# A change to a kernel

A Trainium2 kernel in Tile for eight cores. Each change is traced through the code before it is run; then its result is given, and at the end why.

## The inputs

From the reference program:

~~~python
D_MODEL = 1024
BATCH = 1
SEQ = 2048
DEPTH = 1
CTX_LEN = 256
GRID_W = 64
ROPE_THETA = 10000.0
Q_BLOCK = 128
LN_EPS = 1e-5
RMS_EPS = 1e-6
SUBLN_EPS = 1e-5
MLA_HEADS = 8
MLA_NOPE = 64
MLA_ROPE = 32
MLA_V = 64
MLA_Q_LORA = 384
MLA_KV_LORA = 256
MLA_WIDTH = MLA_HEADS * MLA_V
MLA_SCALE = (MLA_NOPE + MLA_ROPE) ** -0.5
DIFF_HEADS = 4
DIFF_HD = 64
DIFF_WIDTH = DIFF_HEADS * 2 * DIFF_HD
DIFF_SCALE = DIFF_HD ** -0.5
IN_SPLITS = (
    MLA_Q_LORA,
    MLA_KV_LORA,
    MLA_ROPE,
    MLA_WIDTH,
    DIFF_WIDTH,
    DIFF_WIDTH,
    DIFF_WIDTH,
    DIFF_WIDTH,
    2 * D_MODEL,
)
N_IN = sum(IN_SPLITS)
IN_OFFSETS = tuple(int(o) for o in np.cumsum(IN_SPLITS)[:-1])
ALPHA = (2 * DEPTH) ** 0.25
BETA = (8 * DEPTH) ** -0.25
kernel_name = "hybrid_mla_diffattn_dit_layer"
_drawn_inputs = setup_float32
def setup_float32(seed: int = 0) -> dict:
    key = jax.random.key(0)
    ks = jax.random.split(key, 20)
    nrm = lambda k, shape, s: jax.random.normal(k, shape, jnp.float32) * s
    L, D = DEPTH, D_MODEL
    return {
        "x": nrm(ks[0], (BATCH, SEQ, D), 1.0),
        "c": nrm(ks[1], (BATCH, D), 1.0),
        "ctx": nrm(ks[2], (BATCH, CTX_LEN, D), 1.0),
        "c_ctx": nrm(ks[3], (D,), 1.0),
        "w_mod": nrm(ks[4], (L, D, 3 * D), 0.5 * D ** -0.5),
        "b_mod": nrm(ks[5], (L, 3 * D), 0.01),
        "w_in": nrm(ks[6], (L, D, N_IN), D ** -0.5),
        "mla_q_norm": 1.0 + nrm(ks[7], (L, MLA_Q_LORA), 0.01),
        "mla_kv_norm": 1.0 + nrm(ks[8], (L, MLA_KV_LORA), 0.01),
        "w_uq": nrm(ks[9], (L, MLA_Q_LORA, MLA_HEADS * (MLA_NOPE + MLA_ROPE)), MLA_Q_LORA ** -0.5),
        "w_ukv": nrm(ks[10], (L, MLA_KV_LORA, MLA_HEADS * (MLA_NOPE + MLA_V)), MLA_KV_LORA ** -0.5),
        "diff_lambda": nrm(ks[11], (L, 4, DIFF_HD), 0.1),
        "diff_subln": 1.0 + nrm(ks[12], (L, 2 * DIFF_HD), 0.01),
        "w_oa": nrm(ks[13], (L, MLA_WIDTH, D), BETA * MLA_WIDTH ** -0.5),
        "w_ob": nrm(ks[14], (L, DIFF_WIDTH, D), BETA * DIFF_WIDTH ** -0.5),
        "w_out": nrm(ks[15], (L, D, D), BETA * D ** -0.5),
        "ln_g": 1.0 + nrm(ks[16], (L, D), 0.01),
        "ln_b": nrm(ks[17], (L, D), 0.01),
    }
def setup_float32(seed=0):
    import zlib
    import numpy as np
    out = dict(_drawn_inputs(seed))
    spreads = {}
    factors = {'ctx': 8.0,
     'c_ctx': 8.0,
     'b_mod': 8.0,
     'mla_q_norm': 8.0,
     'mla_kv_norm': 8.0,
     'w_uq': 8.0,
     'w_ukv': 6.794,
     'diff_lambda': 8.0,
     'diff_subln': 64.0,
     'w_oa': 6.748,
     'ln_g': 31.871,
     'ln_b': 32.84,
     'w_ob': 3.148}
    for name, (base, spread) in spreads.items():
        noise = np.random.default_rng([zlib.crc32(name.encode()), seed]).standard_normal(out[name].shape)
        drawn = base * np.exp(spread * noise) if base else spread * noise
        out[name] = __import__('jax').numpy.asarray(drawn.astype(out[name].dtype))
    for name, factor in factors.items():
        out[name] = (out[name] * factor).astype(out[name].dtype)
    return out
def setup_inputs():
    return {k: jnp.asarray(v).astype(jnp.bfloat16) for k, v in setup_float32(0).items()}
~~~

## The kernel

This version passes the check below. Parts that the changes do not touch are left out, as marked.

~~~python
import numpy as np
from contextlib import ExitStack
from concourse import mybir
import concourse.bass as bass
from concourse.kernels.custom_comms.mesh import tile_mesh_allgather_device, tile_mesh_alltoall_device
F32 = mybir.dt.float32
R32 = mybir.dt.float32r
BF = mybir.dt.bfloat16
ACT = mybir.ActivationFunctionType
ALU = mybir.AluOpType
AX = mybir.AxisListType
ALL = ("core_a", "core_b", "hbm")
GROUPS = [list(range(8))]
MLA_SCALE = 96.0 ** -0.5
DIFF_SCALE = 64.0 ** -0.5
ALPHA = 2.0 ** 0.25
def input_shard_spec():
    return {
        "x": (None, ALL, None),
        "w_mod": (None, None, ALL),
        "b_mod": (None, ALL),
    }
def _rope_rows(d_dim, half, tok):
    inv = 10000.0 ** (-np.arange(half, dtype=np.float64) / half)
    pos = [tok // 64, tok % 64]
    ang = np.zeros((d_dim, len(tok)))
    for d in range(d_dim):
        ang[d] = pos[d // (2 * half)] * inv[d % half]
    return np.cos(ang), np.sin(ang)
def _rope_perm(d_dim, half):
    p = np.zeros((d_dim, d_dim))
    for d in range(d_dim):
        if d % (2 * half) < half:
            p[d + half, d] = -1.0
        else:
            p[d - half, d] = 1.0
    return p
def kernel(tc, ins, outs):
# ... lines 39 to 43 left out
    for r in range(8):
# ... lines 45 to 47 left out
        td.append(np.tile(np.stack([cd, sd], 1)[:, :, None, :], (2, 1, 2, 1)))
        tq.append(np.tile(np.stack([cq_, sq_], 1), (4, 1, 1)))
# ... lines 50 to 55 left out
    cst_d = nc.inline_tensor(cst.astype(bf16), name="cst_d")
    w_in = ins["w_in"][0].rearrange("(k p) n -> p k n", p=128)
    E = mybir.EngineType
    with ExitStack() as st:
        per = st.enter_context(tc.sbuf_pool(name="per", bufs=1, side="left"))
        wgp = st.enter_context(tc.sbuf_pool(name="wgp", bufs=3, side="left"))
        wk = st.enter_context(tc.sbuf_pool(name="wk", bufs=2, side="left"))
        PE_ = tc.sbuf_pool(name="pe", bufs=1, side="right")
        pe = PE_.__enter__()
        WS = tc.sbuf_pool(name="wsm", bufs=3, side="right")
        wsm = WS.__enter__()
        PA = tc.sbuf_pool(name="pa", bufs=1, side="right")
        pa_ = PA.__enter__()
        PG = tc.psum_pool(name="psg0", bufs=8)
        psg0 = PG.__enter__()
        gen_pool = [psg0]
        st.enter_context(tc.manual_schedule(engines={E.PE, E.DVE, E.Activation, E.Pool, E.SP}))
        U = lambda f, *a: (lambda: f(*a))
        def gen(shape, dtype=F32, name="g"):
            return gen_pool[0].tile(shape, dtype, name=name, tag="g")
        def aux(shape, dtype=F32, name="x"):
            return psx.tile(shape, dtype, name=name, tag="x")
        def wtile(n, name="wg"):
            return wgp.tile([128, 8, n], BF, name=name, tag="wg")
        def stile(shape, name):
            return wsm.tile(shape, BF, name=name, tag="ws")
        def hold(t, src):
            nc.vector.tensor_copy(t, src)
        cin = per.tile([128, 2, 8], BF, name="cin")
        nc.sync.dma_start(out=cin[:, 0, :], in_=ins["c"][0].rearrange("(p k) -> p k", k=8))
        nc.sync.dma_start(out=cin[:, 1, :], in_=ins["c_ctx"].rearrange("(p k) -> p k", k=8))
        bm = per.tile([1, 384], BF, name="bm")
        nc.sync.dma_start(out=bm[:], in_=ins["b_mod"][0:1, :])
        wm = stile([128, 8, 384], "wm")
        nc.scalar.dma_start(out=wm[:], in_=ins["w_mod"][0].rearrange("(p k) n -> p k n", k=8))
        xo = per.tile([128, 2, 1024], BF, name="xo")
        nc.sync.dma_start(out=xo[:], in_=ins["x"][0].rearrange("(i p) d -> p i d", p=128))
        cstb = per.tile([128, 3, 128], BF, name="cstb")
        nc.sync.dma_start(out=cstb[:], in_=cst_d[:, :, :])
        idb, prd = cstb[:, 0, :], cstb[:, 1, :]
        co = pa_.tile([128, 2, 1024], BF, name="co")
        nc.sync.dma_start(out=co[:], in_=ins["ctx"][0].rearrange("(i p) d -> p i d", p=128))
        QTd = per.tile([128, 2176], BF, name="QTd")
        KTd = per.tile([128, 2304], BF, name="KTd")
        Vd = per.tile([128, 18, 129], BF, name="Vd")
        QT = per.tile([128, 2048], R32, name="QT")
        KT = per.tile([128, 2304], R32, name="KT")
        Vm = per.tile([128, 18, 65], BF, name="Vm")
        onf = pe.tile([128, 256], F32, name="onf")
        nc.gpsimd.memset(onf[:], 1.0)
        one4 = per.tile([1, 2, 2], BF, name="one4")
        nc.vector.memset(one4[:], 0.0)
        nc.vector.memset(one4[:, :, 0:1], 1.0)
        onesb = per.tile([128, 128], BF, name="onesb")
# ... lines 110 to 116 left out
        ones = pe.tile([128, 2], R32, name="ones")
        nc.vector.tensor_copy(ones[:], onf[:, 0:2])
        th = per.tile([128, 2, 8], F32, name="th")
        nc.scalar.activation(th[:], cin[:], ACT.Tanh, scale=0.5)
        s2 = per.tile([128, 2, 8], F32, name="s2")
        nc.vector.scalar_tensor_tensor(s2[:], th[:], 1.0, cin[:], op0=ALU.add, op1=ALU.mult)
        nc.vector.tensor_scalar(s2[:], s2[:], 0.5, None, op0=ALU.mult)
        sc = per.tile([128, 8, 2, 2], BF, name="sc")
        nc.vector.tensor_copy(sc[:, :, :, 0], s2[:].rearrange("p v k -> p k v"))
        nc.vector.tensor_tensor(sc[:, :, :, 1], s2[:].rearrange("p v k -> p k v"), sc[:, :, :, 0], op=ALU.subtract)
        for j in range(9):
            nc.scalar.copy(KT[96:128, j * 256:(j + 1) * 256], onf[96:128, :])
        for j in range(4):
            nc.scalar.activation(QT[96:128, j * 256:(j + 1) * 256], onf[96:128, :], ACT.Copy, scale=0.0)
        pm = gen([128, 3, 2, 2])
        for j in range(3):
            for k in range(8):
                nc.tensor.matmul(pm[:, j].rearrange("p v h -> p (v h)"), wm[:, k, j * 128:(j + 1) * 128], sc[:, k].rearrange("p v h -> p (v h)"), start=(k == 0), stop=False)
            nc.tensor.matmul(pm[:, j].rearrange("p v h -> p (v h)"), bm[0:1, j * 128:(j + 1) * 128], one4[:].rearrange("p v h -> p (v h)"), start=False, stop=True)
        m6 = per.tile([128, 3, 2], F32, name="m6")
        nc.vector.tensor_reduce(m6[:], pm[:], axis=AX.X, op=ALU.add)
        mod8 = per.tile([128, 8, 6], F32, name="mod8")
        tile_mesh_allgather_device(tc, mod8[:], m6[:].rearrange("p j v -> p (j v)"), "R p f -> S p R f", replica_groups=GROUPS)
        pid = nc.sync.partition_id()
        pid_act = nc.scalar.partition_id()
        src = m6[0:1, 0, 0:1]
        qnb = pe.tile([128, 5], BF, name="qnb")
        wc1 = stile([128, 8, 288], "wc1")
        wc2 = stile([128, 8, 384], "wc2")
        tabd = pe.tile([128, 2, 2, 256], BF, name="tabd")
        tabq = pe.tile([128, 2, 256], F32, name="tabq")
        wdk, wdq, wdv = wtile(512, "wdk"), wtile(512, "wdq"), wtile(512, "wdv")
        wukv = stile([128, 2, 8, 128], "wukv")
        wukvR = pe.tile([128, 2, 1024], R32, name="wukvR")
        wuqR = pe.tile([128, 3, 768], R32, name="wuqR")
        wcr = pe.tile([128, 2, 128], R32, name="wcr")
        for t in (wc1[0:1, 0, 0:1], qnb[0:1, 0:1], wc2[0:1, 0, 0:1], wdk[0:1, 0, 0:1], tabd[0:1, 0, 0, 0:1], wdq[0:1, 0, 0:1], tabq[0:1, 0, 0:1], wdv[0:1, 0, 0:1]):
            hold(t, src)
        nc.sync.dma_start(out=wc1[:], in_=w_in[:, :, 384:672])
        nc.sync.dma_start(out=qnb[:, 0:3], in_=ins["mla_q_norm"][0].rearrange("(k p) -> p k", p=128))
        nc.sync.dma_start(out=qnb[:, 3:5], in_=ins["mla_kv_norm"][0].rearrange("(k p) -> p k", p=128))
        nc.sync.dma_start(out=wc2[:], in_=w_in[:, :, 0:384])
        nc.sync.dma_start(out=wdk[:], in_=w_in[:, :, 1696:2208])
        nc.sync.dma_start(out=tabd[:], in_=tab_d[bass.ds(pid, 1)].rearrange("o d c b t -> (o d) c b t"))
        nc.sync.dma_start(out=wdq[:], in_=w_in[:, :, 1184:1696])
        nc.sync.dma_start(out=tabq[:], in_=tab_q[bass.ds(pid, 1)].rearrange("o d c t -> (o d) c t"))
        nc.sync.dma_start(out=wukv[:].rearrange("p k h n -> p k (h n)"), in_=ins["w_ukv"][0].rearrange("(k p) n -> p k n", p=128))
        wuq = stile([128, 3, 8, 96], "wuq")
        nc.sync.dma_start(out=wuq[:].rearrange("p k h n -> p k (h n)"), in_=ins["w_uq"][0].rearrange("(k p) n -> p k n", p=128))
        nc.sync.dma_start(out=wdv[:], in_=w_in[:, :, 2208:2720])
        idf = per.tile([128, 128], F32, name="idf")
        nc.vector.tensor_copy(idf[:], idb)
        idr = per.tile([128, 128], R32, name="idr")
        nc.vector.tensor_copy(idr[:], idb)
        prq = pe.tile([128, 128], R32, name="prq")
        nc.vector.tensor_copy(prq[:], cstb[:, 2, :])
        xT = pa_.tile([128, 2, 8, 128], BF, name="xT")
        cT = pa_.tile([128, 2, 8, 128], BF, name="cT")
# ... lines 175 to 180 left out
        for p in range(2):
            pt = gen([128, 8, 128], BF)
            for k in range(8):
                nc.tensor.transpose(pt[:, k, :], co[:, p, k * 128:(k + 1) * 128], idb)
            pts_c.append(pt)
        mod = per.tile([128, 24, 2], F32, name="mod")
        nc.vector.tensor_copy(mod[:].rearrange("p b v -> p (b v)"), mod8[:].rearrange("p r s -> p (r s)"))
        nc.vector.tensor_scalar(mod[:, 8:16, :], mod[:, 8:16, :], 1.0, None, op0=ALU.add)
        for p in range(2):
            nc.vector.tensor_copy(cT[:, p], pts_c[p][:])
        wcR = pa_.tile([128, 8, 672], R32, name="wcR")
        hr = pa_.tile([128, 8, 512], R32, name="hr")
        hball = per.tile([128, 8, 512], BF, name="hball")
# ... lines 194 to 203 left out
        craw = pa_.tile([128, 2, 512], F32, name="craw")
# ... lines 205 to 211 left out
        for t in range(2):
            csq = wk.tile([128, 512], R32, name="csq", tag="w1")
# ... lines 214 to 216 left out
        kraw = pa_.tile([128, 256], R32, name="kraw")
# ... lines 218 to 222 left out
        qn = pe.tile([128, 5], F32, name="qn")
        nc.vector.tensor_copy(qn[:], qnb[:])
        cqR = pe.tile([128, 3, 256], R32, name="cqR")
        csqq = []
        for t in range(3):
# ... lines 228 to 230 left out
            csq = wk.tile([128, 256], R32, name="csq", tag=("w2", "w2", "w3")[t])
# ... lines 232 to 242 left out
        ka = pa_.tile([128, 256], F32, name="ka")
        kb = pa_.tile([128, 256], F32, name="kb")
        krs = pe.tile([128, 256], R32, name="krs")
# ... lines 246 to 260 left out
        def rsqrt(*a):
            for f in rsqrt_steps(*a):
                f()
        sK = pe.tile([64, 8, 256], BF, name="sK")
        sQ = pe.tile([64, 8, 256], BF, name="sQ")
        sV = pe.tile([128, 8, 2, 129], BF, name="sV")
        sMV = pe.tile([128, 8, 2, 65], BF, name="sMV")
        nc.gpsimd.memset(sV[:, :, :, 128:129], 1.0)
        nc.gpsimd.memset(sMV[:, :, :, 64:65], 2.0)
        def qk_mm(w, jj):
            pq_ = gen([128, 2, 256])
            for b in range(2):
                j = 2 * jj + b
                for k in range(8):
                    nc.tensor.matmul(pq_[:, b, :], w[:, k, j * 128:(j + 1) * 128], hball[:, k, 256:512], start=(k == 0), stop=(k == 7))
            qk = wk.tile([128, 2, 256], BF, name="qk", tag="w1")
            nc.scalar.copy(qk[:], pq_[:])
            return qk, jj
        def qk_rope(st_, dst, between=()):
# ... lines 280 to 283 left out
            t1 = wk.tile([128, 2, 256], BF, name="t1", tag="w2")
            nc.vector.tensor_tensor(t1[:], qk[:], tabd[:, 0], op=ALU.mult)
            between[0]()
            t2 = wk.tile([128, 2, 256], BF, name="t2", tag="w3")
# ... lines 288 to 296 left out
        rc6 = pe.tile([128, 3, 6], F32, name="rc6")
# ... lines 298 to 307 left out
        for i in range(6):
            dg = pa_.tile([128, 128], F32, name=f"dgr{i}")
            nc.vector.tensor_scalar(dg[:], idf[:], rc6[:, 2, i:i + 1], None, op0=ALU.mult)
            dgs.append(dg)
        def v_mm(t):
            pv = gen([128, 4, 128])
            for k in range(8):
                nc.tensor.matmul(pv[:].rearrange("p a b -> p (a b)"), hball[:, k, 256 + t * 128:384 + t * 128], wdv[:, k, :], start=(k == 0), stop=(k == 7))
            nc.scalar.copy(sV[:, 0::2, t, 0:128], pv[:])
            nc.scalar.copy(sV[:, 1::2, t, 0:128], pv[:])
# ... lines 318 to 336 left out
        nc.scalar.copy(Vd[:, 0:2, 0:128], pv[:])
        def exchange(pairs):
            with tc.collective(replica_groups=GROUPS, shared_outs=[o for o, _ in pairs], sems=len(pairs)) as cc:
                for (o, i), sem in zip(pairs, cc.sems):
                    if len(i.shape) == 3:
                        cc.remote_dma_broadcast_einops(o, i, remote_sem=sem, rearrange="R p S f -> S p R f")
                    else:
                        cc.remote_dma_broadcast_einops(o, i, remote_sem=sem, repeat="R p f -> S p R f")
                for (o, _), sem in zip(pairs, cc.sems):
                    cc.wait_inc(sem, 16, acquire=[o])
        exchange([(KTd[0:64, 256:2304].rearrange("d (r i) -> d r i", r=8), sK[:]),
                  (QTd[0:64, 0:2048].rearrange("d (r i) -> d r i", r=8), sQ[:]),
                  (Vd[:, 2:18, :].rearrange("p (r t) d -> p r (t d)", r=8), sV[:].rearrange("p h t d -> p h (t d)"))])
        nc.vector.tensor_tensor(ka[96:128], kraw[96:128], tabq[96:128, 0, :], op=ALU.mult)
        nc.vector.tensor_tensor(kb[96:128], prot[96:128], tabq[96:128, 1, :], op=ALU.mult)
        nc.vector.tensor_tensor(krs[64:96], ka[96:128], kb[96:128], op=ALU.add)
        kax = per.tile([64, 1], F32, name="kax")
        kab = per.tile([64, 1], BF, name="kab")
        nc.vector.tensor_reduce(kax[:], KTd[0:64, 256:2304], axis=AX.X, op=ALU.max, apply_absolute_value=True)
        nc.vector.tensor_scalar(kab[:], kax[:], -1.01, None, op0=ALU.mult)
        def chunk(Q, rows, c):
            return Q[0:rows, 0:2048].rearrange("d (r p i) -> d p r i", r=8, p=2)[:, c // 2, 4 * (c % 2):4 * (c % 2) + 4, :]
        HD = dict(i=0, Q=QTd, K=KTd, mr=64, sr=128, V=Vd, dv=128, scale=DIFF_SCALE)
        HM = dict(i=1, Q=QT, K=KT, mr=96, sr=128, V=Vm, dv=64, scale=MLA_SCALE)
        nmax = per.tile([128, 2, 4, 4], R32, name="nmax")
        xmax = per.tile([128, 2, 5], F32, name="xmax")
        rcp = per.tile([128, 2, 1], F32, name="rcp")
        xmr = per.tile([128, 5], F32, name="xmr")
        nmr = per.tile([128, 4], F32, name="nmr")
        def max_piece(H, c, qt, g):
            nm, mx = nmax[:, H["i"], c], xmax[:, qt % 2]
            q0 = (4 * (c % 2) + qt) * 256 + (c // 2) * 128
            n = 512 if g < 4 else 256
            pm_ = gen([128, 512])
            nc.tensor.matmul(pm_[:, 0:n], H["Q"][0:H["mr"], q0:q0 + 128], H["K"][0:H["mr"], g * 512:g * 512 + n], start=True, stop=True)
            nc.vector.tensor_reduce(mx[:, g:g + 1], pm_[:, 0:n], axis=AX.X, op=ALU.max)
            if g == 4:
                nc.vector.tensor_reduce(nm[:, qt:qt + 1], mx, axis=AX.X, op=ALU.max, negate=True)
        def max_full(H, c):
            return [(0.26 if g < 4 else 0.13, U(max_piece, H, c, qt, g)) for qt in range(4) for g in range(5)] + [(0.3, U(max_end, H, c))]
        def max_bound(H, c):
            qa = wk.tile([64, 4, 128], BF, name="qa", tag="w2") if c == 0 else p2.tile([64, 4, 128], BF, name=f"qa{c}")
            fs["qa", c] = qa
            nc.vector.scalar_tensor_tensor(qa[:], chunk(H["Q"], 64, c), -1.0, chunk(H["Q"], 64, c), op0=ALU.mult, op1=ALU.max)
        def max_bound2(H, c):
            qa, pb = fs["qa", c], gen([128, 4])
            for qt in range(4):
                nc.tensor.matmul(pb[:, qt:qt + 1], qa[:, qt, :], kab[:], start=True, stop=True)
            nm = nmax[:, H["i"], c]
            nc.vector.scalar_tensor_tensor(nm, pb[:], 60.0 / DIFF_SCALE, nm, op0=ALU.add, op1=ALU.min)
        def max_ctx(H, c, u):
            pm_ = gen([128, 2, 256])
            for i in range(2):
                q0 = (4 * (c % 2) + 2 * u + i) * 256 + (c // 2) * 128
                nc.tensor.matmul(pm_[:, i, :], H["Q"][0:H["mr"], q0:q0 + 128], H["K"][0:H["mr"], 0:256], start=True, stop=True)
            nc.vector.tensor_reduce(nmax[:, H["i"], c, 2 * u:2 * u + 2], pm_[:], axis=AX.X, op=ALU.max, negate=True)
        def max_end(H, c):
            nm = nmax[:, H["i"], c]
            ptm = gen([1, 4, 128])
            for qt in range(4):
                nc.tensor.matmul(ptm[:, qt, :], nm[:, qt:qt + 1], idr[:], start=True, stop=True)
            r = H["mr"]
            nc.vector.tensor_copy(chunk(H["Q"], r + 1, c)[r:r + 1], ptm[:])
        fs = {}
        max_bound(HD, 0)
        max_ctx(HD, 0, 0)
# ... lines 403 to 409 left out
                nc.tensor.matmul(rqp[:, b, i * 128:(i + 1) * 128], onf[:, 0:128], dgs[4 + i][:], start=True, stop=True)
        rq = pe.tile([128, 2, 256], F32, name="rq")
        rkvs = wk.tile([128, 512], F32, name="rkvs", tag="w1")
        nc.scalar.copy(rkvs[:], rkv[:])
        nc.scalar.copy(rq[:], rqp[:])
        max_bound2(HD, 0)
        max_end(HD, 0)
        ckv = pe.tile([128, 2, 512], R32, name="ckv")
        for t in range(2):
            nc.vector.scalar_tensor_tensor(ckv[:, t, :], craw[:, t, :], qn[:, 3 + t:4 + t], rkvs[:], op0=ALU.mult, op1=ALU.mult)
        PA.__exit__(None, None, None)
        WS.__exit__(None, None, None)
        PG.__exit__(None, None, None)
        PS = tc.sbuf_pool(name="ps", bufs=1, side="right")
        ps_ = PS.__enter__()
        sMK = ps_.tile([64, 8, 256], R32, name="sMK")
        sMQ = ps_.tile([96, 8, 256], R32, name="sMQ")
        p2 = st.enter_context(tc.sbuf_pool(name="p2", bufs=1, side="left"))
        pp = st.enter_context(tc.sbuf_pool(name="pp", bufs=4, side="left"))
        pst = st.enter_context(tc.psum_pool(name="pst", bufs=3))
        psx = st.enter_context(tc.psum_pool(name="psx", bufs=1))
        psa = st.enter_context(tc.psum_pool(name="psa", bufs=2))
        psg = st.enter_context(tc.psum_pool(name="psg", bufs=2))
        gen_pool[0] = psg
        def mla_k(jj):
            pk = gen([128, 2, 256])
            for b in range(2):
                j = 2 * jj + b
                for k in range(2):
                    nc.tensor.matmul(pk[:, b, :], wukvR[:, k, j * 128:(j + 1) * 128], ckv[:, k, 256:512], start=(k == 0), stop=(k == 1))
            nc.scalar.copy(sMK[:, 4 * jj:4 * jj + 3:2, :], pk[0:64])
            nc.vector.tensor_copy(sMK[:, 4 * jj + 1:4 * jj + 4:2, :], pk[64:128])
        def mla_v(t):
            pv = gen([128, 8, 64])
            for k in range(2):
                nc.tensor.matmul(pv[:].rearrange("p a b -> p (a b)"), ckv[:, k, 256 + t * 128:384 + t * 128], wukvR[:, k, 512:1024], start=(k == 0), stop=(k == 1))
            nc.scalar.copy(sMV[:, :, t, 0:64], pv[:])
        def mla_kv_ctx():
            pkn = gen([128, 256])
            for k in range(2):
                nc.tensor.matmul(pkn[:], wcr[:, k, :], ckv[:, k, 0:256], start=(k == 0), stop=(k == 1))
            nc.scalar.copy(KT[0:64, 0:256], pkn[0:64, :])
            pvm = gen([128, 2, 64])
            for i in range(2):
                for k in range(2):
                    nc.tensor.matmul(pvm[:, i, :], ckv[:, k, i * 128:(i + 1) * 128], wcr[:, k, 64:128], start=(k == 0), stop=(k == 1))
            nc.scalar.copy(Vm[:, 0:2, 0:64], pvm[:])
        def mla_rope():
            pr_ = gen([128, 2, 256])
            for b in range(2):
                for k in range(3):
                    nc.tensor.matmul(pr_[:, b, :], wuqR[:, k, b * 128:(b + 1) * 128], cqR[:, k, :], start=(k == 0), stop=(k == 2))
            qs = ps_.tile([128, 2, 256], R32, name="qs")
            nc.vector.tensor_tensor(qs[:], pr_[:], rq[:], op=ALU.mult)
            ta = ps_.tile([128, 2, 256], F32, name="ta")
            for b in range(2):
                nc.gpsimd.tensor_tensor(ta[:, b, :], qs[:, b, :], tabq[:, 0, :], op=ALU.mult)
            fs["rope"] = qs, ta
        def mla_nope(jj):
            pn = gen([128, 2, 256])
            for b in range(2):
                j = 2 * jj + b
                for k in range(3):
                    nc.tensor.matmul(pn[:, b, :], wuqR[:, k, 256 + j * 128:384 + j * 128], cqR[:, k, :], start=(k == 0), stop=(k == 2))
            for o in range(2):
                nc.vector.tensor_tensor(sMQ[0:64, 4 * jj + o:4 * jj + o + 3:2, :], pn[64 * o:64 * o + 64], rq[64 * o:64 * o + 64], op=ALU.mult)
        def mla_rope_end():
            qs, ta = fs["rope"]
            prt = gen([128, 2, 256])
            nc.tensor.matmul(prt[:], prq[:], qs[:], start=True, stop=True)
            tb = ps_.tile([128, 2, 256], F32, name="tb")
            for b in range(2):
                nc.vector.tensor_tensor(tb[:, b, :], prt[:, b, :], tabq[:, 1, :], op=ALU.mult)
            for hh in range(4):
                nc.vector.tensor_tensor(sMQ[64:96, hh:hh + 5:4, :], ta[32 * hh:32 * hh + 32], tb[32 * hh:32 * hh + 32], op=ALU.add)
        def mla_exchange():
            exchange([(KT[64:96, 256:2304].rearrange("d (r i) -> d r i", r=8), krs[64:96]),
                      (KT[0:64, 256:2304].rearrange("d (r i) -> d r i", r=8), sMK[:]),
                      (Vm[:, 2:18, :].rearrange("p (r t) d -> p r (t d)", r=8), sMV[:].rearrange("p h t d -> p h (t d)")),
                      (QT[0:96, :].rearrange("d (r i) -> d r i", r=8), sMQ[:])])
        wgs = {}
        scr = per.tile([1, 16], BF, name="scr")
        def after(i, src):
            nc.sync.dma_start(out=scr[0:1, i:i + 1], in_=src)
        def gate_load(b):
            base = (672, 2720, 3232, 3744, 4256, 4768)[b]
            wgs[b] = wtile(512)
            nc.sync.dma_start(out=wgs[b][:], in_=w_in[:, :, base:base + 512])
        after(0, sV[0:1, 7, 1, 0:1])
        gate_load(1)
# ... lines 500 to 503 left out
        gT = p2.tile([128, 8, 256], BF, name="gT")
        thT = p2.tile([128, 16, 256], BF, name="thT")
        def gate_unit(b, jj):
            box = {}
            def mm(i, k0):
                if "p" not in box:
                    box["p"] = aux([128, 2, 256])
                j = 2 * jj + i
                for k in range(k0, k0 + 4):
                    nc.tensor.matmul(box["p"][:, i, :], wgs[b][:, k, j * 128:(j + 1) * 128], hball[:, k, 256:512], start=(k == 0), stop=(k == 7))
            def end():
                pg, j0 = box["p"], b * 4 + 2 * jj
                if b < 2:
                    tg = wk.tile([128, 2, 256], BF, name="tg", tag="w2")
                    gg = wk.tile([128, 2, 256], BF, name="gg", tag="w3")
                    nc.scalar.activation(tg[:], pg[:], ACT.Tanh, scale=0.5)
                    nc.scalar.copy(gg[:], pg[:])
                    nc.gpsimd.tensor_tensor(tg[:], tg[:], gg[:], op=ALU.mult)
                    nc.gpsimd.tensor_tensor(gT[:, j0:j0 + 2, :], tg[:], gg[:], op=ALU.add)
                else:
                    nc.scalar.activation(thT[:, j0 - 8:j0 - 6, :], pg[:], ACT.Tanh, scale=0.5)
            def last():
                mm(1, 4)
                end()
            return [(0.5, U(mm, 0, 0)), (0.5, U(mm, 0, 4)), (0.5, U(mm, 1, 0)), (0.5, last)]
        sub = per.tile([128, 1], F32, name="sub")
        subb = per.tile([128, 1], BF, name="subb")
        nlam = per.tile([128, 1], F32, name="nlam")
        fo = woab = wout = lng = lnb = dl = gbc = og1 = st6 = mv = epst = None
        def open_last():
            nonlocal fo, woab, wout, lng, lnb, dl, gbc, og1, st6, mv, epst
# ... lines 535 to 537 left out
            woab = fo.tile([128, 8, 1024], BF, name="woab")
            wout = fo.tile([128, 8, 1024], BF, name="wout")
            nc.sync.dma_start(out=subb[:], in_=ins["diff_subln"][0].rearrange("(p o) -> p o", o=1))
            lng = fo.tile([128, 1024], BF, name="lng")
            lnb = fo.tile([128, 1024], BF, name="lnb")
            nc.sync.dma_start(out=lng[:], in_=ins["ln_g"][0].partition_broadcast(128))
            nc.sync.dma_start(out=lnb[:], in_=ins["ln_b"][0].partition_broadcast(128))
            dl = fo.tile([128, 4, 64], BF, name="dl")
# ... lines 546 to 553 left out
            for i in range(2):
                nc.sync.dma_start(out=wout[:, 4 * i:4 * i + 4, :], in_=ins["w_out"][0].rearrange("(k p) n -> p k n", p=128)[:, 4 * i:4 * i + 4, :])
                after(9 + i, wout[0:1, 4 * i + 3, 1023:1024])
            gate_load(2)
            after(7, wgs[2][0:1, 7, 511:512])
            gate_load(0)
            gbc = fo.tile([128, 1024], BF, name="gbc")
            og1 = fo.tile([128, 2, 8, 512], BF, name="og")
            st6 = fo.tile([128, 2, 6], F32, name="st6")
            mv = fo.tile([128, 6], F32, name="mv")
            epst = fo.tile([128, 1], F32, name="epst")
            nc.gpsimd.memset(epst[:], 1e-5 / ALPHA ** 2)
        def prep_lam():
            nc.vector.tensor_scalar(sub[:], subb[:], 0.5 * (1.0 - (0.8 - 0.6)), None, op0=ALU.mult)
            lp = fo.tile([128, 2, 64], F32, name="lp")
            nc.vector.tensor_tensor(lp[:], dl[:, 0::2, :], dl[:, 1::2, :], op=ALU.mult)
            ls = fo.tile([128, 2], F32, name="ls")
            nc.vector.tensor_reduce(ls[:], lp[:], axis=AX.X, op=ALU.add)
            le = fo.tile([128, 2], F32, name="le")
            nc.scalar.activation(le[:], ls[:], ACT.Exp)
            nc.vector.tensor_tensor(nlam[:], le[:, 1:2], le[:, 0:1], op=ALU.subtract)
            nc.vector.tensor_scalar(nlam[:], nlam[:], -(0.8 - 0.6), None, op0=ALU.add)
        def prep_wob(k):
            nc.gpsimd.tensor_scalar(woab[:, 4 + k, :], woab[:, 4 + k, :], sub[:], None, op0=ALU.mult)
        dg8 = p2.tile([128, 8, 128], BF, name="dg8")
        def prep_diag(j):
            nc.gpsimd.tensor_scalar(dg8[:, j, :], idb, mod[:, 16 + j, 0:1], 0.5 / ALPHA, op0=ALU.mult, op1=ALU.mult)
        def prep_gate(h):
            pgb = aux([128, 4, 128])
            for j in range(4):
                nc.tensor.matmul(pgb[:, j, :], onesb[:], dg8[:, 4 * h + j, :], start=True, stop=True)
            nc.vector.tensor_copy(gbc[:, h * 512:(h + 1) * 512], pgb[:].rearrange("p a b -> p (a b)"))
        def prep_wout(k):
            nc.gpsimd.tensor_tensor(wout[:, k, :], wout[:, k, :], gbc[:], op=ALU.mult)
        oDa = p2.tile([128, 16, 128], BF, name="oDa")
        oD = [oDa[:, 8 * p:8 * p + 8] for p in range(2)]
        oM = [p2.tile([128, 8, 64], BF, name=f"oM{p}") for p in range(2)]
        rD = [p2.tile([128, 8, 128], BF, name=f"rD{p}") for p in range(2)]
        rM = [p2.tile([128, 8, 64], BF, name=f"rM{p}") for p in range(2)]
        def norm_d(p):
            od = fo.tile([128, 4, 128], F32, name="od")
            nc.vector.scalar_tensor_tensor(od[:], rD[p][:, 1::2, :], nlam[:], rD[p][:, 0::2, :], op0=ALU.mult, op1=ALU.add)
            sq = fo.tile([128, 4, 128], F32, name="sq")
            nc.vector.tensor_tensor(sq[:], od[:], od[:], op=ALU.mult)
            ms = fo.tile([128, 4], F32, name="ms")
            nc.vector.tensor_reduce(ms[:], sq[:], axis=AX.X, op=ALU.add)
            mt = fo.tile([128, 3, 4], F32, name="mt")
            rsqrt(mt[:, 2], ms[:], 128.0, 1e-5, (mt[:, 0], mt[:, 1]))
            odn = fo.tile([128, 4, 128], BF, name=f"odn{p}")
            for h in range(4):
                nc.vector.tensor_scalar(odn[:, h, :], od[:, h, :], mt[:, 2, h:h + 1], None, op0=ALU.mult)
            fs["odn", p] = odn
        def trans(p, m):
            if m == 0:
                fs["oT", p] = fo.tile([128, 8, 128], BF, name=f"oT{p}")
            oT = fs["oT", p]
            ptt = gen([128, 4, 128], BF)
            lo = 4 - 4 * m
            for t in range(4):
                src = fs["odn", p][:, t, :] if m == 0 else rM[p][:, 2 * t:2 * t + 2, :].rearrange("p a b -> p (a b)")
                nc.tensor.transpose(ptt[:, t, :], src, idb)
            nc.vector.tensor_tensor(oT[:, lo:lo + 4, :], ptt[:], gT[:, lo:lo + 4, p * 128:(p + 1) * 128], op=ALU.mult)
        def branch(p, m, h):
            box = {}
            lo = 4 - 4 * m
            def mm(j):
                if j == 0:
                    box["p"] = gen([128, 4, 128])
                    if (m, h) == (0, 0):
                        fs["ub", p] = fo.tile([128, 8, 128], BF, name=f"ub{p}")
                        fs["uT", p] = fo.tile([128, 8, 128], BF, name=f"uT{p}")
                oT, pa = fs["oT", p], box["p"]
                dc = (h * 4 + j) * 128
                for k in range(4):
                    nc.tensor.matmul(pa[:, j, :], woab[:, lo + k, dc:dc + 128], oT[:, lo + k, :], start=(k == 0), stop=(k == 3))
                if j < 3:
                    return
                ub, uT = fs["ub", p], fs["uT", p]
                hs = slice(h * 4, h * 4 + 4)
                if m == 0:
                    nc.vector.scalar_tensor_tensor(ub[:, hs, :], thT[:, 8 + h * 4:12 + h * 4, p * 128:(p + 1) * 128], 1.0, pa[:], op0=ALU.add, op1=ALU.mult)
                else:
                    ua = fo.tile([128, 4, 128], BF, name="ua")
                    nc.vector.scalar_tensor_tensor(ua[:], thT[:, hs, p * 128:(p + 1) * 128], 1.0, pa[:], op0=ALU.add, op1=ALU.mult)
                    nc.vector.tensor_tensor(uT[:, hs, :], ua[:], ub[:, hs, :], op=ALU.add)
            return [(0.27, U(mm, j)) for j in range(4)]
        def zx(p, h):
            fs["z", h] = gen([128, 512])
            nc.tensor.matmul(fs["z", h][:], idb, xo[:, p, h * 512:(h + 1) * 512], start=True, stop=False)
        def zhalf(p, h):
            def mm(j):
                pz = fs["z", h]
                nc.tensor.matmul(pz[:], fs["uT", p][:, j, :], wout[:, j, h * 512:(h + 1) * 512], start=False, stop=(j == 7))
                if j == 7:
                    nc.vector.bn_stats(out=st6[:, h, :], in_=pz[:])
            return [(0.27, U(mm, j)) for j in range(8)]
        def lnorm(p, fast):
            nc.vector.bn_aggr(out=mv[:, 0:2], in_=st6[:])
            if fast:
                nc.scalar.activation(mv[:, 2:3], mv[:, 1:2], ACT.Sqrt, bias=epst[:])
            else:
                rsqrt(mv[:, 3:4], mv[:, 1:2], 1.0, 1e-5 / ALPHA ** 2, (mv[:, 4:5], mv[:, 5:6]))
            t, zn = [], []
            for h in range(2):
                t.append(fo.tile([128, 512], F32, name=f"zt{h}"))
                zn.append(fo.tile([128, 512], BF, name=f"zn{p}{h}"))
                hs = slice(h * 512, (h + 1) * 512)
                nc.vector.scalar_tensor_tensor(t[h][:], fs["z", h][:], mv[:, 0:1], lng[:, hs], op0=ALU.subtract, op1=ALU.mult)
                if fast and h == 0:
                    nc.vector.reciprocal(mv[:, 3:4], mv[:, 2:3])
            nc.vector.scalar_tensor_tensor(zn[0][:], t[0][:], mv[:, 3:4], lnb[:, 0:512], op0=ALU.mult, op1=ALU.add)
            if fast:
                t2 = fo.tile([128, 512], BF, name="zt2")
                nc.scalar.activation(t2[:], t[1][:], ACT.Copy, scale=mv[:, 3:4])
                nc.vector.tensor_tensor(zn[1][:], t2[:], lnb[:, 512:1024], op=ALU.add)
            else:
                nc.vector.scalar_tensor_tensor(zn[1][:], t[1][:], mv[:, 3:4], lnb[:, 512:1024], op0=ALU.mult, op1=ALU.add)
            fs["zn", p] = zn
        def send(cc, p, og):
            for h in range(2):
                cc.remote_dma_broadcast_einops(og[h], fs["zn", p][h][:], remote_sem=cc.sems[h], repeat="R p f -> S p R f")
            for h in range(2):
                cc.wait_inc(cc.sems[h], 16, acquire=[og[h]])
        def store(p, og):
            o4 = out[0].rearrange("(r a i) d -> a i r d", r=8, a=2)[p]
            for h in range(2):
                nc.sync.dma_start(out=o4[:, :, h * 512:(h + 1) * 512], in_=og[h])
        def send0():
            og = fs["og"] = [wtile(512, f"og{h}")[:] for h in range(2)]
            with tc.collective(replica_groups=GROUPS, shared_outs=og, sems=2) as cc:
                send(cc, 0, og)
        chunks = [(HD, c) for c in range(4)] + [(HM, c) for c in range(4)]
        ptr = p2.tile([128, 2, 128], BF, name="ptr")
        okf = p2.tile([128, 4, 4], BF, name="okf")
        steps_ = [(n, kt) for n in range(8) for kt in range(18)]
        pts = {}
        pos = {}
        def scores(H, c, kt):
            ps = pst.tile([128, 4, 128], F32, name="ps")
            nc.tensor.matmul(ps[:], H["K"][0:H["sr"], kt * 128:(kt + 1) * 128], chunk(H["Q"], H["sr"], c), start=True, stop=True)
            pt = pp.tile([128, 4, 128], BF, name="pt")
            nc.scalar.activation(pt[:], ps[:], ACT.Exp, scale=H["scale"])
            return pt
        def accumulate(H, po, pt, kt):
            per_bank = 4 // len(po)
            for qt in range(4):
                nc.tensor.matmul(po[qt // per_bank][:, qt % per_bank, :], pt[:, qt, :], H["V"][:, kt, :],
                                 start=(kt == 0 and qt % per_bank == 0), stop=(kt == 17), skip_group_check=True)
        def finish(H, c, po):
            dv, n = H["dv"], po[0].shape[1]
            rc = wk.tile([128, 4, 1], F32, name="rc")
            o = (oD if dv == 128 else oM)[c // 2]
            for bk in range(len(po)):
                nc.vector.reciprocal(rc[:, bk * n:(bk + 1) * n, :], po[bk][:, :, dv:dv + 1])
            for bk in range(len(po)):
                r = 4 * (c % 2) + bk * n
                nc.vector.tensor_tensor(o[:, r:r + n, :], po[bk][:, :, 0:dv], rc[:, bk * n:(bk + 1) * n, :].to_broadcast([128, n, dv]), op=ALU.mult)
        def s_kt(i):
            n, kt = steps_[i]
            H, c = chunks[n]
            pts[i] = scores(H, c, kt)
        def pv_kt(i):
            n, kt = steps_[i]
            H, c = chunks[n]
            if kt == 0:
                nb = 1 if H["dv"] == 64 else 2
                pos[n] = [psa.tile([128, 4 // nb, H["dv"] + 1], F32, name="po") for _ in range(nb)]
            po = pos[n]
            accumulate(H, po, pts.pop(i), kt)
            if kt == 17:
                finish(H, c, po)
                if n < 4:
                    per_bank = 4 // len(po)
                    for bk in range(len(po)):
                        nc.vector.tensor_scalar(okf[:, n, bk * per_bank:(bk + 1) * per_bank], po[bk][:, :, H["dv"]], 1e-20, None, op0=ALU.is_gt)
        flg = {}
        def flag(lo, hi):
            w = (hi - lo) * 4
            pf = gen([1, w])
            nc.tensor.matmul(pf[:], onesb[:, 0:1], okf[:, lo:hi, :].rearrange("p a b -> p (a b)"), start=True, stop=True)
            fs_ = p2.tile([1, 2], F32, name=f"fs{lo}")
            nc.vector.tensor_reduce(fs_[:, 0:1], pf[:], axis=AX.X, op=ALU.add)
            fi = p2.tile([1, 1], mybir.dt.int32, name=f"fi{lo}")
            nc.vector.tensor_scalar(fi[:], fs_[:, 0:1], 128.0 * w - 0.5, None, op0=ALU.is_lt)
            flg[lo] = fi
        def redo(lo, hi):
            v = nc.values_load(flg[lo][0:1, 0:1], min_val=0, max_val=1)
            with tc.If(v > 0):
                with tc.For_i(2 * lo, 2 * hi, 1) as i:
                    off = (i // 4) * 128 + ((i // 2) % 2) * 1024 + (i % 2) * 512
                    for qt in range(2):
                        for g in range(5):
                            n = 512 if g < 4 else 256
                            pm_ = gen([128, 512])
                            nc.tensor.matmul(pm_[:, 0:n], QTd[0:64, bass.ds(off + qt * 256, 128)], KTd[0:64, g * 512:g * 512 + n], start=True, stop=True)
# ... lines 749 to 755 left out
                    po = gen([128, 2, 129])
                    for kt in range(18):
                        ps = aux([128, 2, 128])
                        nc.tensor.matmul(ps[:], KTd[:, kt * 128:(kt + 1) * 128], qc(0, 128), start=True, stop=True)
                        nc.scalar.activation(ptr[:], ps[:], ACT.Exp, scale=DIFF_SCALE)
                        for qt in range(2):
                            nc.tensor.matmul(po[:, qt, :], ptr[:, qt, :], Vd[:, kt, :], start=(kt + qt == 0), stop=(kt == 17), skip_group_check=True)
                    nc.vector.reciprocal(rcp[:], po[:, :, 128:129])
                    nc.vector.tensor_tensor(oDa[:, bass.ds(2 * i, 2), :], po[:, :, 0:128], rcp[:].to_broadcast([128, 2, 128]), op=ALU.mult)
        def run(pieces):
            for _, f in pieces:
                f()
        def spread_over(pieces, lo, hi, slots):
            total = sum(c for c, _ in pieces) + 1e-9
            at = 0.0
            for c, f in pieces:
                slots[min(hi - 1, lo + int((hi - lo) * at / total))].append(f)
                at += c
        whole = lambda pieces: (sum(c for c, _ in pieces), U(run, pieces))
        Z = lambda f, *a: [(0.0, U(f, *a))]
        S3 = 18
        slots = [[[] for _ in range(S3)] for _ in range(8)]
        every = [slots[n][q] for n in range(8) for q in range(S3)]
        for n in range(3):
            H, c = chunks[n + 1]
            spread_over(Z(max_bound, H, c), 4, 5, slots[n])
            spread_over([(0.3, U(max_ctx, H, c, 0)), (0.3, U(max_ctx, H, c, 1)), (0.3, U(max_bound2, H, c)), (0.3, U(max_end, H, c))], 8, 15, slots[n])
        mla_prep = [U(mla_k, 0), U(mla_k, 1), U(mla_v, 0), U(mla_v, 1), mla_rope, U(mla_nope, 0), U(mla_nope, 1), mla_rope_end, mla_kv_ctx, mla_exchange, open_last]
        spread_over([(1.0, f) for f in mla_prep], 1, 12, slots[0])
        spread_over([p for c in range(4) for p in max_full(HM, c)], S3, 4 * S3 - 1, every)
        gates = [[] for _ in every]
        spread_over([p for b in (1, 4, 5) for jj in range(2) for p in gate_unit(b, jj)] + [(0.4, U(prep_gate, 0)), (0.4, U(prep_gate, 1))] + [p for jj in range(2) for p in gate_unit(3, jj)], 6, 4 * S3, gates)
        for q, g in enumerate(gates):
            for i, f in enumerate(g):
                every[q].insert(2 * i + 1, f)
        spread_over([(1, U(prep_diag, j)) for j in range(8)], 2, S3, slots[1])
        spread_over([(1, prep_lam)] + [(1, U(prep_wob, k)) for k in range(4)], 0, 6, slots[3])
        spread_over([(1, U(prep_wout, k)) for k in range(8)], 4, S3, slots[3])
        spread_over([whole(gate_unit(b, jj)) for b in (2, 0) for jj in range(2)], 12, S3 + 10, slots[4] + slots[5])
        spread_over(Z(flag, 0, 4), 3, 4, slots[4])
        spread_over(Z(redo, 0, 4) + Z(exchange, [(rD[p][:], oD[p]) for p in range(2)]), 7, 8, slots[4])
        spread_over(Z(norm_d, 0), 13, 14, slots[4])
        spread_over(Z(norm_d, 1), 3, 4, slots[5])
        spread_over([(0.3, U(trans, 0, 0))] + branch(0, 0, 0) + branch(0, 0, 1), 10, S3, slots[5])
        spread_over(Z(exchange, [(rM[0][:], oM[0][:])]), 0, 1, slots[6])
        spread_over([(0.3, U(trans, 0, 1))] + branch(0, 1, 0) + branch(0, 1, 1) + [(0.3, U(zx, 0, 0)), (0.3, U(zx, 0, 1))] + zhalf(0, 0) + zhalf(0, 1), 4, 15, slots[6])
        spread_over(Z(lnorm, 0, False) + Z(send0), 16, 17, slots[6])
        spread_over([(0.3, U(trans, 1, 0))] + branch(1, 0, 0) + branch(1, 0, 1), 4, 17, slots[7])
        s_kt(0)
        s_kt(1)
        for i, (n, kt) in enumerate(steps_):
            if i + 2 < len(steps_):
                s_kt(i + 2)
            for f in slots[n][kt]:
                f()
            pv_kt(i)
        nc.scalar.activation(mv[:, 5:6], epst[:], ACT.Sqrt)
        exchange([(rM[1][:], oM[1][:])])
        for h in range(2):
            fs["z", h] = pst.tile([128, 512], F32, name="ps")
        for i in range(5):
            for h in range(2):
                nc.tensor.matmul(fs["z", h][:], idb, xo[:, 1, h * 512:(h + 1) * 512], start=True, stop=(i < 4))
        after(11, rM[1][0:1, 7, 63:64])
        store(0, fs["og"])
        og = [og1[:, h] for h in range(2)]
        with tc.collective(replica_groups=GROUPS, shared_outs=og, sems=2) as cc:
            trans(1, 1)
            for h in range(2):
                run(branch(1, 1, h))
            for h in range(2):
                run(zhalf(1, h))
            lnorm(1, True)
            send(cc, 1, og)
        store(1, og)
~~~

## The check

Each version is built for the chip and then run in the instruction-level simulator with its race detector on. The run must end, and the outputs must be finite and agree with the reference within bounds. A version can fail by a data race, a semaphore race, a deadlock, NaN or inf, wrong values, a read of memory that it has not written, or a refusal by the build. The simulator fills memory that was never written with NaN and refuses most reads of bytes that still belong to an earlier tile. Tile gives a tile its slot at its first write; tiles of one tag take their slots in the order in which the code first writes them, while other ready work may be reordered; a deadlock over slots is found when the kernel is built. The race detector takes semaphore waits and drains, with what follows from them, as order. Queue order serves between TensorE's matmuls and transposes, except in the row-tile case below; on another engine it does not order a compute instruction's write after an earlier compute instruction's read, whatever the distance. It also counts as data races, when nothing orders them, two engines on one PSUM bank and 32-partition quadrant, reads included; two matmuls from different row tiles of one tiling mode into one bank and quadrant; and two Pool instructions in which different Q7 cores both read or both write the same 16 partitions, the cores being counted from each operand's start partition. A wait on an engine's compute instruction covers its earlier compute instructions. Most reads of SBUF or PSUM bytes last written under another tensor's name are refused, padding included.

## Change 1, to the kernel above

~~~diff
--- before.py
+++ after.py
@@ -87,7 +87,7 @@
         bm = per.tile([1, 384], BF, name="bm")
         nc.sync.dma_start(out=bm[:], in_=ins["b_mod"][0:1, :])
         wm = stile([128, 8, 384], "wm")
-        nc.scalar.dma_start(out=wm[:], in_=ins["w_mod"][0].rearrange("(p k) n -> p k n", k=8))
+        nc.sync.dma_start(out=wm[:], in_=ins["w_mod"][0].rearrange("(p k) n -> p k n", k=8))
         xo = per.tile([128, 2, 1024], BF, name="xo")
         nc.sync.dma_start(out=xo[:], in_=ins["x"][0].rearrange("(i p) d -> p i d", p=128))
         cstb = per.tile([128, 3, 128], BF, name="cstb")
@@ -425,7 +425,7 @@
         sMK = ps_.tile([64, 8, 256], R32, name="sMK")
         sMQ = ps_.tile([96, 8, 256], R32, name="sMQ")
         p2 = st.enter_context(tc.sbuf_pool(name="p2", bufs=1, side="left"))
-        pp = st.enter_context(tc.sbuf_pool(name="pp", bufs=4, side="left"))
+        pp = st.enter_context(tc.sbuf_pool(name="pp", bufs=6, side="left"))
         pst = st.enter_context(tc.psum_pool(name="pst", bufs=3))
         psx = st.enter_context(tc.psum_pool(name="psx", bufs=1))
         psa = st.enter_context(tc.psum_pool(name="psa", bufs=2))
@@ -653,21 +653,21 @@
                 nc.scalar.activation(mv[:, 2:3], mv[:, 1:2], ACT.Sqrt, bias=epst[:])
             else:
                 rsqrt(mv[:, 3:4], mv[:, 1:2], 1.0, 1e-5 / ALPHA ** 2, (mv[:, 4:5], mv[:, 5:6]))
-            t, zn = [], []
-            for h in range(2):
-                t.append(fo.tile([128, 512], F32, name=f"zt{h}"))
-                zn.append(fo.tile([128, 512], BF, name=f"zn{p}{h}"))
-                hs = slice(h * 512, (h + 1) * 512)
-                nc.vector.scalar_tensor_tensor(t[h][:], fs["z", h][:], mv[:, 0:1], lng[:, hs], op0=ALU.subtract, op1=ALU.mult)
-                if fast and h == 0:
-                    nc.vector.reciprocal(mv[:, 3:4], mv[:, 2:3])
-            nc.vector.scalar_tensor_tensor(zn[0][:], t[0][:], mv[:, 3:4], lnb[:, 0:512], op0=ALU.mult, op1=ALU.add)
+            zn = [fo.tile([128, 512], BF, name=f"zn{p}{h}") for h in range(2)]
+            t = [fo.tile([128, 512], F32, name="zt0"), fo.tile([128, 512], BF if fast else F32, name=f"zt1{p}")]
+            z0, z1, mean, rstd, g, b = fs["z", 0], fs["z", 1], mv[:, 0:1], mv[:, 3:4], lng, lnb
+            nc.vector.scalar_tensor_tensor(t[0][:], z0[:], mean, g[:, 0:512], op0=ALU.subtract, op1=ALU.mult)
             if fast:
-                t2 = fo.tile([128, 512], BF, name="zt2")
-                nc.scalar.activation(t2[:], t[1][:], ACT.Copy, scale=mv[:, 3:4])
-                nc.vector.tensor_tensor(zn[1][:], t2[:], lnb[:, 512:1024], op=ALU.add)
+                nc.vector.reciprocal(rstd, mv[:, 2:3])
+                nc.vector.scalar_tensor_tensor(mv[:, 4:5], mean, -1.0, rstd, op0=ALU.mult, op1=ALU.mult)
+                nc.scalar.activation(t[1][:], z1[:], ACT.Identity, scale=rstd, bias=mv[:, 4:5])
+            nc.vector.scalar_tensor_tensor(zn[0][:], t[0][:], rstd, b[:, 0:512], op0=ALU.mult, op1=ALU.add)
+            if fast:
+                nc.vector.tensor_tensor(t[1][:], t[1][:], g[:, 512:1024], op=ALU.mult)
+                nc.vector.tensor_tensor(zn[1][:], t[1][:], b[:, 512:1024], op=ALU.add)
             else:
-                nc.vector.scalar_tensor_tensor(zn[1][:], t[1][:], mv[:, 3:4], lnb[:, 512:1024], op0=ALU.mult, op1=ALU.add)
+                nc.vector.scalar_tensor_tensor(t[1][:], z1[:], mean, g[:, 512:1024], op0=ALU.subtract, op1=ALU.mult)
+                nc.vector.scalar_tensor_tensor(zn[1][:], t[1][:], rstd, b[:, 512:1024], op0=ALU.mult, op1=ALU.add)
             fs["zn", p] = zn
         def send(cc, p, og):
             for h in range(2):
@@ -804,11 +804,14 @@
         s_kt(0)
         s_kt(1)
         for i, (n, kt) in enumerate(steps_):
-            if i + 2 < len(steps_):
-                s_kt(i + 2)
+            for a in ((2,) if n < 4 else (2, 3) if kt % 2 == 0 else ()):
+                if i + a < len(steps_):
+                    s_kt(i + a)
             for f in slots[n][kt]:
                 f()
-            pv_kt(i)
+            if i:
+                pv_kt(i - 1)
+        pv_kt(len(steps_) - 1)
         nc.scalar.activation(mv[:, 5:6], epst[:], ACT.Sqrt)
         exchange([(rM[1][:], oM[1][:])])
         for h in range(2):
~~~

### Trace

1. The hunks in order.
 - (a) The `wm` load moves from the scalar queue to the sync queue; it touches the `ws` slot of `wm`.
 - (b) Pool `pp` goes from 4 to 6 slots. A `pt` tile is 4·128·2 = 1024 bytes per partition, so the growth is 2 KiB.
 - (c) `lnorm` is rewritten. It touches `zt0`, the new names `zt10` (F32) and `zt11` (BF), `mv[:, 4:5]`, and an `Identity` activation that reads `z1` in PSUM.
 - (d) The main loop: for n ≥ 4 scores are issued in pairs on even kt, and `pv_kt` runs one step later than before, after the slot pieces. It touches `ps` (3 banks), `pt` (6 slots), `po` (2 banks), and everything written by `finish`.

2. Hunk (a). Does anything rely on the scalar queue here? `wm` is read by the first matmuls into `pm`, after Tile's wait on this DMA. The Trainium skill's DMA page says sync and scalar are both HWDGE on the same 16 engines, and that only the completion semaphore gives order. The transfer is plain with no cast, so SP may issue it. Nothing else alters.

3. Hunk (b). The growth is 2 KiB. Pool totals cannot be formed, because `open_last` and several allocations are partly left out. In `fo`, the old `zt0`, `zt1` (F32) and `zt2` (BF) took 2048 + 2048 + 1024 bytes. The new `zt0`, `zt10` and `zt11` take the same 5120. Space gives no finding.

4. Hunk (c), the fast path (p = 1). `mv[:, 2:3]` is written by the `Sqrt` activation. Then `reciprocal(rstd, mv[:, 2:3])` writes column 3, and `scalar_tensor_tensor(mv[:, 4:5], mean, -1.0, rstd, ...)` gives −mean·rstd. `Identity` with that scale and bias gives (z−mean)·rstd. Multiplying by g and adding b is the old formula. Column 4 was scratch for the p = 0 `rsqrt`, and it is rewritten before this read.

5. Are the operands legal? ScalarE may read PSUM and take `[128,1]` pointer scale and bias. `z0` and `z1` are two `ps` tiles, so DVE on `z0` and ACT on `z1` use different banks. `t[1]` and `zn[1]` are SBUF tiles under their own names, written before they are read. The slow path keeps the old arithmetic in another order. Storing the normalised value in BF before g costs rounding like that of the old `zt2`. Hunk (c) closes.

6. Hunk (d), score coverage. Before the loop, indices 0 and 1 are issued. For i = 0..71 each trip issues i+2, so 2..73. At i = 72 (n = 4, kt = 0) 74 and 75 are issued; i = 73 issues none; i = 74 issues 76 and 77. At i = 140 come 142 and 143, and at i = 142 both fail the bound. Every index is issued exactly once, and before its `pts.pop`: `pv_kt(73)` at i = 74, for instance.

7. Slots of `pp`. At i = 74, after the scores, tiles 73..77 are live, which is 5 of 6 slots. In the n < 4 part i−1..i+2 are live, so 4. Each `ps` is released by its own `Exp`, which waits for nothing later than that pair, so three banks rotate without a cycle.

8. Slots of `psa`. `pos[n]` is made in `pv_kt` at kt = 0, after `finish` of the earlier chunk in code order. Chunk 3's two banks are last read by the `okf` writes inside `pv_kt(71)`, now at i = 72. Chunk 4's tile is first written at i = 73. No slot cycle arises.

9. Delaying `pv_kt` also delays `finish`. Chunk n's last index is 18n+17, so its `finish` now runs at i = 18(n+1): step kt = 0 of the next chunk, **after** the loop over `slots[n+1][0]`. The question is which slot pieces read what `finish` writes (`oD`, `oM`), or `okf`, written after it in `pv_kt`, and whether any sits at position 0.

10. The readers, one at a time.
 - `flag(0, 4)` goes to `slots[4][3]`, i = 75. `okf[:, 3]` is written at i = 72, so this is in time.
 - The `redo` and `rD` exchange pieces sit at `slots[4][7]`, i = 79, after `oDa` is complete.
 - `exchange([(rM[1][:], oM[1][:])])` follows the loop and the added `pv_kt(len(steps_) - 1)`, so it too comes after its writer.
 - `spread_over(Z(exchange, [(rM[0][:], oM[0][:])]), 0, 1, slots[6])` has lo = 0 and hi = 1, so its index is min(0, 0) = 0. It runs at `slots[6][0]`, i = 108.

11. Who writes `oM[0]`? `o = (oD if dv == 128 else oM)[c // 2]` with `r = 4 * (c % 2)`. Chunk 4 (HM, c = 0) writes `oM[0][:, 0:4, :]` in `pv_kt(89)`, at i = 90. Chunk 5 (HM, c = 1) writes `oM[0][:, 4:8, :]` in `pv_kt(107)`. The old loop ran that at i = 107. The new loop runs it at i = 108 by `pv_kt(i - 1)`, after `for f in slots[n][kt]: f()` has issued the exchange.

12. Could something else close this? Tile takes dependences from the order in which the code writes the accesses. The exchange reads all of `oM[0][:]` and waits for chunk 4's write. Chunk 5's write becomes a write after that read, so it is held behind the exchange. No other line writes `oM[0][:, 4:8]`: of `oDa` and the `oM` tiles, `redo` writes only `oDa`, and there is no memset of `oM`. The half is therefore unwritten on every core and on every schedule.

13. What do those bytes hold? `oM0` is a bufs=1 tile of the left pool `p2`, entered after `PA` and `WS` exit. Rough sizes are about 80 KiB on the left below `p2`, and well over 100 KiB of `pe`, `wsm` and `pa` on the right (`wcR` alone 21504 bytes, `hr` 16384). So `p2` probably lies over former `pa_` bytes, and the read would be of bytes last written under another tile's name, which is refused. If the place was never written, it holds the NaN fill, and the broadcast reads unwritten memory.

14. Remaining places. Chunk boundaries of HD: `max_end` for the next chunk sits in slots 8..14, before the scores of that chunk issued at kt = 16. The HM maxima end before i = 71, though `s_kt(72)` is issued at i = 70. `spread_over(..., S3, 4 * S3 - 1, every)` caps at position 70, but the `max_end` of c = 0 comes in the first quarter, so it is in time. Neither is changed by the diff for n < 4.

15. Weighing. One fault is certain: the `rM[0]` exchange at `slots[6][0]` reads `oM[0][:, 4:8, :]` before chunk 5's `finish` writes it. It is met at that remote DMA, before any consumer in `trans(0, 1)`. The forecast is a refused read of memory that is unwritten or still holds another tile's data; NaN further on is the lesser possibility, should the read itself be let through.

Verdict before the run: it reads memory that it has not written, or goes out of bounds (chance of passing: 3 in 100).

### Result

The version read memory that it had not written, or went out of bounds.

~~~text
concourse.bass_interp.WorkerFailure: Worker process crashed during simulation: 3 (exit code 1), 4 (exit code 1), 5 (exit code 1), 7 (exit code 1), 8 (exit code 1)
Worker 3 raised RuntimeError: Attempt to read data for sbuf tensor oM0_758 (id: 108) accessed memory that's potentially conflicting with
- wcR_299 (line 191, id: 46)
(The other workers' errors are in this exception's `raised`, and on stderr.)
~~~

## Trying a fix

Steps 11 to 13 found it: worker 3's tensor `oM0_758` is read by the `rM[0]` exchange while its chunk 5 half is unwritten, and those bytes still belong to `wcR_299`. The repair must issue the exchange after `pv_kt(107)`, so one position later.

~~~diff
--- before.py
+++ after.py
@@ -798,5 +798,5 @@
         spread_over(Z(norm_d, 1), 3, 4, slots[5])
         spread_over([(0.3, U(trans, 0, 0))] + branch(0, 0, 0) + branch(0, 0, 1), 10, S3, slots[5])
-        spread_over(Z(exchange, [(rM[0][:], oM[0][:])]), 0, 1, slots[6])
+        spread_over(Z(exchange, [(rM[0][:], oM[0][:])]), 1, 2, slots[6])
         spread_over([(0.3, U(trans, 0, 1))] + branch(0, 1, 0) + branch(0, 1, 1) + [(0.3, U(zx, 0, 0)), (0.3, U(zx, 0, 1))] + zhalf(0, 0) + zhalf(0, 1), 4, 15, slots[6])
         spread_over(Z(lnorm, 0, False) + Z(send0), 16, 17, slots[6])
~~~

`slots[6][1]` runs at i = 109, after `pv_kt(107)` and its `finish` at i = 108, so both halves of `oM[0]` are written. The reader `trans(0, 1)` starts at position 4 and waits for the count. No other slot piece at position 0 reads what `finish` writes, and no slot count or space alters. The remaining risk is a fault in the paired scores or in the rewritten `lnorm` that the early stop hid, which looks small. Chance of passing: 90 in 100.

The patched version passed the check.

The run confirms that nothing printed reads `finish`'s output early any more; the patched version was not run on a chip. The patch cures the fault. It gives up one step of the exchange's lead over `trans(0, 1)`, three left where the failing version had four, and keeps the whole change. Hunks (a) to (c) passed with hunk (d), but no run tested any of them alone.

## Why change 1 failed

Tile takes a dependence from the order in which the code writes the accesses, so a write traced after a read is held behind it and cannot feed it. Refusing bytes last written under another name is the check's rule; the early read is in the code. Before the change `pv_kt(i)` finished index 107 at i = 107, one trip ahead of the exchange. A chip would be harmed (not run): the exchange would push stale bytes, and by `"R p S f -> S p R f"` receivers 4 to 7 would get them.

The trace in hindsight. The forecast was right. Steps 9 to 11 decided it, and they hold. Recounted: 5 live `pt` tiles at i = 74, `wcR` 21504 bytes, `hr` 16384, about 80 KiB of printed tiles on the left below `p2`, and the last HM piece at position 70.

Step 12's "`redo` writes only `oDa`" rests on a partly left-out function. Step 13's placement over `pa_` was a guess from rough sizes; the message settles it by naming a `pa_` tile, and it settles refusal over the NaN fill.

To carry over. When a software-pipelined loop delays a consumer step by one trip, recompute the trip at which each final write lands, and compare it with the trip of every piece that reads that write, counting order inside the trip; a piece pinned to the first slot of the next chunk is the first to be overtaken.
